# A change to a kernel

A Trainium2 kernel in Tile. Each change is traced through the code before it is run; then its result is given, and at the end why.

## The inputs

From the reference program:

~~~python
D_MODEL = 1024
BATCH = 1
SEQ = 1024
DEPTH = 1
DEC_BATCH = 8
DEC_SEQ = 4
PAST_LEN = 2048
PAGE_SIZE = 128
N_HEADS = 8
QK_NOPE = 64
QK_ROPE = 32
QK_HEAD = QK_NOPE + QK_ROPE
V_HEAD = 64
Q_LORA = 384
KV_LORA = 256
ROPE_THETA = 10000.0
Q_BLOCK = 128
D_CONV = D_MODEL // 2
CONV_WIDTH = 31
D_FF = -(-8 * D_MODEL // (3 * 256)) * 256
D_IN = 2 * D_CONV + Q_LORA + KV_LORA + QK_ROPE + 2 * D_MODEL
EPS = 1e-6
kernel_name = "conformer_conv_mla_gated_hybrid_step"
_drawn_inputs = setup_inputs
def setup_inputs(seed: int = 0) -> dict:
    key = jax.random.key(seed)
    ks = jax.random.split(key, 32)
    n_pages = PAST_LEN // PAGE_SIZE
    n_used = DEC_BATCH * n_pages
    n_phys = n_used + n_used // 4
    f32 = jnp.float32
    def w(k, shape, fan_in):
        return jax.random.normal(k, shape, f32) * (fan_in ** -0.5)
    def gain(k, shape):
        return 1.0 + 0.05 * jax.random.normal(k, shape, f32)
    page_table = jax.random.permutation(ks[5], n_phys)[:n_used].reshape(DEC_BATCH, n_pages).astype(jnp.int32)
    return {
        "x_prompt": jax.random.normal(ks[0], (BATCH, SEQ, D_MODEL), f32),
        "x_sample": jax.random.normal(ks[1], (DEC_BATCH, DEC_SEQ, D_MODEL), f32),
        "cache_kv_latent": jax.random.normal(ks[2], (DEPTH, n_phys, PAGE_SIZE, KV_LORA), f32),
        "cache_k_rope": jax.random.normal(ks[3], (DEPTH, n_phys, PAGE_SIZE, QK_ROPE), f32),
        "state_conv": 0.5 * jax.random.normal(ks[4], (DEPTH, DEC_BATCH, CONV_WIDTH - 1, D_CONV), f32),
        "page_table": page_table,
        "norm_mix_g": gain(ks[6], (DEPTH, D_MODEL)),
        "w_in": w(ks[7], (DEPTH, D_MODEL, D_IN), D_MODEL),
        "q_a_norm_g": gain(ks[8], (DEPTH, Q_LORA)),
        "w_uq": w(ks[9], (DEPTH, Q_LORA, N_HEADS * QK_HEAD), Q_LORA),
        "kv_a_norm_g": gain(ks[10], (DEPTH, KV_LORA)),
        "w_uk": w(ks[11], (DEPTH, KV_LORA, N_HEADS, QK_NOPE), KV_LORA),
        "w_uv": w(ks[12], (DEPTH, KV_LORA, N_HEADS, V_HEAD), KV_LORA),
        "q_norm_g": gain(ks[13], (DEPTH, QK_NOPE + QK_ROPE // 2)),
        "k_norm_g": gain(ks[14], (DEPTH, QK_NOPE + QK_ROPE // 2)),
        "w_o_mla": w(ks[15], (DEPTH, N_HEADS * V_HEAD, D_MODEL), N_HEADS * V_HEAD),
        "conv_w": w(ks[16], (DEPTH, CONV_WIDTH, D_CONV), CONV_WIDTH),
        "conv_b": 0.02 * jax.random.normal(ks[17], (DEPTH, D_CONV), f32),
        "conv_ln_g": gain(ks[18], (DEPTH, D_CONV)),
        "conv_ln_b": 0.02 * jax.random.normal(ks[19], (DEPTH, D_CONV), f32),
        "w_conv_out": w(ks[20], (DEPTH, D_CONV, D_MODEL), D_CONV),
        "w_out": w(ks[21], (DEPTH, D_MODEL, D_MODEL), D_MODEL),
        "norm_ffn_g": gain(ks[22], (DEPTH, D_MODEL)),
        "w_gate": w(ks[23], (DEPTH, D_MODEL, D_FF), D_MODEL),
        "w_up": w(ks[24], (DEPTH, D_MODEL, D_FF), D_MODEL),
        "w_down": w(ks[25], (DEPTH, D_FF, D_MODEL), D_FF),
    }
def setup_inputs(seed=0):
    import zlib
    import numpy as np
    out = dict(_drawn_inputs(seed))
    spreads = {}
    factors = {'cache_kv_latent': 2.683,
     'cache_k_rope': 5.086,
     'q_a_norm_g': 8.0,
     'q_norm_g': 8.0,
     'k_norm_g': 8.0,
     'conv_b': 4.168,
     'conv_ln_g': 2.938,
     'conv_ln_b': 8.0}
    for name, (base, spread) in spreads.items():
        noise = np.random.default_rng([zlib.crc32(name.encode()), seed]).standard_normal(out[name].shape)
        drawn = base * np.exp(spread * noise) if base else spread * noise
        out[name] = __import__('jax').numpy.asarray(drawn.astype(out[name].dtype))
    for name, factor in factors.items():
        out[name] = (out[name] * factor).astype(out[name].dtype)
    return out
~~~

## The kernel

This version passes the check below. Parts that the changes do not touch are left out, as marked.

~~~python
import math
from contextlib import ExitStack
import numpy as np
import concourse.bass as bass
import concourse.tile as tile
from concourse import bass_isa, mybir
from concourse.masks import make_identity
F32 = mybir.dt.float32
F32R = mybir.dt.float32r
I32 = mybir.dt.int32
AF = mybir.ActivationFunctionType
ALU = mybir.AluOpType
# ... lines 13 to 17 left out
NP_ = 1024
# ... lines 19 to 23 left out
H = 8
DN, DR, DH, DV = 64, 32, 96, 64
QL, KL = 384, 256
# ... lines 27 to 34 left out
def f(ap):
    return ap.bitcast(F32)
def build(tc, a, o, upto="Z", dbg=None):
    nc = tc.nc
    live = []
    V, S, G, TE, SP = nc.vector, nc.scalar, nc.gpsimd, nc.tensor, nc.sync
# ... lines 41 to 60 left out
    def split(hi, lo, src, eng=None):
        S.copy(hi, src)
        (eng or V).tensor_tensor(out=lo, in0=src, in1=f(hi), op=ALU.subtract)
    def rsqrt(r, v, t):
        V.tensor_scalar(out=r.bitcast(I32), in0=v.bitcast(I32), scalar1=-0.5, scalar2=1597463007.0, op0=ALU.mult, op1=ALU.add)
        for _ in range(3):
            V.scalar_tensor_tensor(out=t, in0=r, scalar=-0.5, in1=r, op0=ALU.mult, op1=ALU.mult)
            V.tensor_tensor(t, t, v, ALU.mult)
            V.scalar_tensor_tensor(out=r, in0=t, scalar=1.5, in1=r, op0=ALU.add, op1=ALU.mult)
            yield
# ... lines 71 to 79 left out
    csT = cp.tile([P, 2, NS], F32, name="csT")
# ... lines 81 to 136 left out
        G.tensor_tensor(out=st[:n, 2:3], in0=st[:n, 1:2], in1=nhalf[:n, 0:1], op=ALU.pow)
# ... lines 138 to 158 left out
        G.tensor_tensor(out=st2[:n, 4:6], in0=st2[:n, 2:4], in1=nhalf[:n, 0:2], op=ALU.pow)
# ... lines 160 to 164 left out
        G.tensor_tensor(out=pr[:n, 1, :], in0=pr[:n, 0, :], in1=cc[:n, i, :], op=ALU.mult)
        G.tensor_tensor(out=pr[:n, 2, 0:16], in0=pr[:n, 0, 16:32], in1=ss[:n, i, 0:16], op=ALU.mult)
        G.tensor_tensor(out=pr[:n, 2, 16:32], in0=pr[:n, 0, 0:16], in1=ss[:n, i, 16:32], op=ALU.mult)
        G.tensor_tensor(out=pe_all[:n, i, :], in0=pr[:n, 1, :], in1=pr[:n, 2, :], op=ALU.add)
# ... lines 169 to 176 left out
    def back(i):
# ... lines 178 to 186 left out
        if i == 8:
            S.copy(csT, p2[:, 0:2, :n])
    pw = psa.tile([P, 4, P], F32, tag="u", name="pw", bufs=2)
    for _ in range(20):
# ... lines 191 to 334 left out
    def adv(k):
        for _ in range(k):
# ... lines 337 to 352 left out
    def ln_b(q):
        cs = slice(q * CH, (q + 1) * CH)
        V.tensor_tensor(y[:, :, cs], y[:, :, cs], lnp[q][:, :CH].unsqueeze(1).to_broadcast([P, 4, CH]), ALU.subtract)
# ... lines 356 to 367 left out
        G.tensor_tensor(out=st[:, 1], in0=st[:, 0], in1=nhalf[:SUB, 0:4], op=ALU.pow)
        lnp[q] = pb.tile([SUB, 4, P], F32, tag="lnrb", name="lnrb", bufs=1)
        V.tensor_copy(lnp[q], st[:, 1].unsqueeze(2).to_broadcast([SUB, 4, P]))
    def ln_c(q):
        cs = slice(q * CH, (q + 1) * CH)
        pr = psb.tile([P, 512], F32, tag="s", name="ps", bufs=8)
        for j in range(4):
            TE.transpose(pr[:, j * SUB:(j + 1) * SUB], lnp[q][:, j], ident[:SUB, :SUB])
        V.tensor_tensor(y[:, :, cs], y[:, :, cs], pr[:, :CH].unsqueeze(1).to_broadcast([P, 4, CH]), ALU.mult)
        for c2 in range(2):
            sz = pb.tile([P, 2, CH], F32, tag="up", name="sz", bufs=2)
            for c in (2 * c2, 2 * c2 + 1):
                g_, b_ = gsm[:, 4 + c:5 + c], gsm[:, 8 + c:9 + c]
                S.activation(sz[:, c % 2], y[:, c, cs], AF.Sigmoid, scale=g_, bias=b_)
                V.tensor_scalar(out=y[:, c, cs], in0=y[:, c, cs], scalar1=g_, scalar2=b_, op0=ALU.mult, op1=ALU.add)
            ys = y[:, 2 * c2:2 * c2 + 2, cs]
            V.tensor_tensor(ys, ys, sz, ALU.mult)
            split(cvh[:, 2 * c2:2 * c2 + 2, cs], cvl[:, 2 * c2:2 * c2 + 2, cs], ys)
    gates = iter(range(1, 16))
    def g(k=0, then=None):
        gate(next(gates), then)
        adv(k)
    glu(0)
    glu(1)
    adv(27)
    g(9)
    glu(2)
    adv(18)
    g(9)
    g(9)
    glu(3)
    adv(18)
    for _ in range(6):
        g(9)
    adv(1000)
    for q in range(NCH):
        ln_a(q)
    g()
    g()
    def mean(q):
        ln_mm(q)
        ln_b(q)
    def var(q):
        ln_var(q)
        if q:
            ln_c(q - 1)
    g(then=mean)
    g(then=var)
    g(then=lambda q: q == 0 and ln_c(2))
    w_c = [wload(wp, a["w_conv_out"][0, :, 0:2 * P], 4, 2 * P)]
    g()
    psb.release()
    pb.release()
    hp.release()
    usp.release()
    if stop("B"):
        return
    fpre = pool("fpre", side="right")
    qab = fpre.tile([P, 512], F32, tag="f0", name="qab").rearrange("p (k h q) -> p k h q", k=2, h=H)
    qpe = fpre.tile([P, 264], F32, tag="f1", name="qpe")[:, 0:256].rearrange("p (h q) -> p h q", h=H)
    sN = fpre.tile([P, 264], F32, tag="f2", name="sN")[:NS, 0:256].rearrange("p (b h t) -> p b h t", b=NB, h=H)
    idx = fpre.tile([P, NB], I32, name="idx")
    idx2 = fpre.tile([P, 2, NB], I32, name="idx2")
    qkv = pool("qkv", side="right")
# ... lines 432 to 438 stand in the diff
        wl = dp.tile([P, kb, n], F32R, name=name + "l")
        for k in range(kb):
            m = n if n <= 512 else n // 2
            for c0 in range(0, n, m):
                wr = dq.tile([P, 512], F32, tag="wnr", name="wnr", bufs=2)
                SP.dma_start(wr[:, :m], src[k * P:(k + 1) * P, c0:c0 + m])
                split(wh[:, k, c0:c0 + m], wl[:, k, c0:c0 + m], wr[:, :m], G)
        return wh, wl
    def ck(i):
        t = vhl[:, 4 + i // 2].rearrange("p h a d -> p (h a d)")[:, i % 2 * 512:(i % 2 + 1) * 512]
        return t.rearrange("p (a k q) -> p a k q", a=2, k=2)
    def d_splitk(i):
        split(ck(i)[:, 0], ck(i)[:, 1], cT[:, 3:5, i * P:(i + 1) * P])
    cqs = {}
    def d_splitq(i):
        n, t0 = tok(i), i * P
        ch = dq.tile([P, 3, P], F32R, tag="ch", name="ch", bufs=3)
        cl = dq.tile([P, 3, P], F32R, tag="cl", name="cl", bufs=3)
        split(ch[:, :, :n], cl[:, :, :n], cT[:, 0:3, t0:t0 + n])
        cqs[i] = (ch, cl)
    psc = pool("psc", space=PSUM)
    sgs = []
    corder = [(2 * m2 + e, q) for m2 in range(4) for q in range(NCH) for e in range(2)]
    def c_in():
        m, q = corder[len(sgs)]
        sgs.append(kn[:, len(sgs) % 8].rearrange("p h d -> p (h d)")[:, :CH])
        SP.dma_start(sgs[-1], sg_d[m, :, q * CH:(q + 1) * CH])
    for _ in range(4):
        c_in()
    for m2 in range(4):
        if m2 < 3:
            w_c.append(wload(wp, a["w_conv_out"][0, :, (m2 + 1) * 2 * P:(m2 + 2) * 2 * P], 4, 2 * P, G))
        if m2 == 1:
            wuq = wnat(dq, a["w_uq"][0], 3, H * DH, "wuq")
        if m2 == 2:
            wuk = wnat(dq, a["w_uk"][0].rearrange("c h d -> c (h d)"), 2, H * DN, "wuk")
            gq = dq.tile([P, DH], F32, name="gq")
            gk = dq.tile([P, DH], F32, name="gk")
            for gt, nm in ((gq, "q_norm_g"), (gk, "k_norm_g")):
                SP.dma_start(gt[:, 0:80], a[nm][0].partition_broadcast(P))
                SP.dma_start(gt[:, 80:96], a[nm][0, 64:80].partition_broadcast(P))
            V.scalar_tensor_tensor(out=gq, in0=gq, scalar=-SCALE, in1=gk, op0=ALU.mult, op1=ALU.mult)
            d_splitq(8)
            d_splitq(0)
        if m2 == 3:
            for i in range(4):
                d_splitk(i)
            d_splitq(1)
            for i in range(4, 8):
                d_splitk(i)
        for n_ in range(6 * m2, 6 * m2 + 6):
            m, q = corder[n_]
            pq = tmm1(psc, w_c[m2], 4, m % 2 * P, cvh, cvl, q)
            sg = sgs[n_]
            V.tensor_tensor(sg, pq[:, :CH], sg, ALU.mult)
            if len(sgs) < 8 * NCH:
                c_in()
            SP.dma_start(m1_d[m, :, q * CH:(q + 1) * CH], sg)
    psc.release()
    cvp.release()
    wp.release()
    if stop("C"):
        return
    pd_ = pool("pd", side="right")
    psd = pool("psd", space=PSUM)
    wuv = wnat(pd_, a["w_uv"][0].rearrange("c h d -> c (h d)"), 2, H * DV, "wuv")
    pe2 = pd_.tile([P, NT], F32, name="pe2")
    pes = pd_.tile([P, NT, DR], F32, name="pes")
    S.activation(pes, pe_all, AF.Square)
    V.tensor_reduce(pe2, pes, AX.X, ALU.add)
    qs = pd_.tile([NS, H, DH], F32, name="qs")
    wukr = pd_.tile([P, 2, 512], F32, name="wukr")
    SP.dma_start(wukr, a["w_uk"][0].rearrange("(k p) h d -> p k (h d)", p=P))
    pts = pd_.tile([P, NB], I32, name="pts")
    for pg in range(NPG):
        SP.dma_start(pts[8 * pg:8 * pg + 8, :], a["page_table"][:, pg].partition_broadcast(8))
    sub = pd_.tile([P, NB], I32, name="sub")
    G.iota(sub, pattern=[[0, NB]], base=0, channel_multiplier=1)
    V.tensor_single_scalar(sub, sub, 7, op=ALU.bitwise_and)
    V.scalar_tensor_tensor(out=idx, in0=pts, scalar=8.0, in1=sub, op0=ALU.mult, op1=ALU.add)
    V.tensor_scalar(out=idx2[:, 0], in0=idx, scalar1=2.0, scalar2=None, op0=ALU.mult)
    V.tensor_scalar(out=idx2[:, 1], in0=idx, scalar1=2.0, scalar2=1.0, op0=ALU.mult, op1=ALU.add)
    pks, sts = {}, {}
    def d_qk(i):
        n = tok(i)
        ch, cl = cqs[i]
        if i == 8 or i % 2 == 0:
            sts[i // 2] = pd_.tile([P, 3, 2, 2, H], F32, tag="std", name="std", bufs=3)
        st, z = sts[i // 2], i % 2
        if i < 8:
            pk = pks[i] = psd.tile([P, 512], F32, tag="s", name="pk", bufs=4)
            mm3(pk[:n], range(2), lambda k: (ck(i)[:, 0, k], ck(i)[:, 1, k]),
                lambda k: (wuk[0][:, k, :], wuk[1][:, k, :]))
            sk = pd_.tile([P, H, DH], F32, tag="sqd", name="skd", bufs=3)
            S.activation(sk[:, :, 0:DN], pk.rearrange("p (h d) -> p h d", h=H), AF.Square)
            S.copy(kn[:, i, :, 0:DN], pk.rearrange("p (h d) -> p h d", h=H))
            V.tensor_reduce(st[:, 0, 1, z], sk[:, :, 0:DN], AX.X, ALU.add)
            V.tensor_scalar(out=st[:, 0, 1, z], in0=st[:, 0, 1, z], scalar1=pe2[:, i:i + 1], scalar2=None, op0=ALU.add)
            if i > 5:
                G.tensor_copy(kn[:, i, :, DN:], pe_all[:, i, :].unsqueeze(1).to_broadcast([P, H, DR]))
        pq = psd.tile([P, 2, 512], F32, tag="d", name="pq", bufs=2)
        for bk in range(2):
            mm3(pq[:n, bk, :384], range(3), lambda k: (ch[:, k, :n], cl[:, k, :n]),
                lambda k: (wuq[0][:, k, bk * 384:(bk + 1) * 384], wuq[1][:, k, bk * 384:(bk + 1) * 384]))
        qt = qn[:, i] if i < 8 else qs
        sq = pd_.tile([P, H, DH], F32, tag="sqd", name="sqd", bufs=3)
        S.activation(sq[:n].rearrange("p (b h) d -> p b (h d)", b=2), pq[:n, :, :384], AF.Square)
        S.copy(qt[:n].rearrange("p (b h) d -> p b (h d)", b=2), pq[:n, :, :384])
        V.tensor_reduce(st[:n, 0, 0, z], sq[:n], AX.X, ALU.add)
        r1 = pd_.tile([P, 2, H, DR], F32, tag="r1", name="r1", bufs=2)
        G.tensor_tensor(out=r1[:n, 0], in0=qt[:n, :, DN:], in1=cc[:n, i, :].unsqueeze(1).to_broadcast([n, H, DR]), op=ALU.mult)
        G.tensor_tensor(out=r1[:n, 1, :, 0:16], in0=qt[:n, :, DN + 16:], in1=ss[:n, i, 0:16].unsqueeze(1).to_broadcast([n, H, 16]), op=ALU.mult)
        G.tensor_tensor(out=r1[:n, 1, :, 16:32], in0=qt[:n, :, DN:DN + 16], in1=ss[:n, i, 16:32].unsqueeze(1).to_broadcast([n, H, 16]), op=ALU.mult)
        G.tensor_tensor(out=qt[:n, :, DN:], in0=r1[:n, 0], in1=r1[:n, 1], op=ALU.add)
    def d_stats(j):
# ... lines 554 to 561 stand in the diff
        r = [sts[i // 2][:n, 2, w, i % 2] for w in range(2)]
        qt = qn[:, i] if i < 8 else qs
        V.tensor_tensor(qt[:n], qt[:n], r[0].unsqueeze(2).to_broadcast([n, H, DH]), ALU.mult)
        if i == 8:
            V.tensor_tensor(qs, qs, gq[:n].unsqueeze(1).to_broadcast([n, H, DH]), ALU.mult)
            return
        G.tensor_tensor(out=kn[:, i, :, 0:DN], in0=kn[:, i, :, 0:DN],
                        in1=r[1].unsqueeze(2).to_broadcast([P, H, DN]), op=ALU.mult)
        G.tensor_tensor(out=kn[:, i, :, DN:], in0=pe_all[:, i, :].unsqueeze(1).to_broadcast([P, H, DR]),
                        in1=r[1].unsqueeze(2).to_broadcast([P, H, DR]), op=ALU.mult)
    def d_v(i):
        pvv = psd.tile([P, 512], F32, tag="s", name="pvv", bufs=4)
        mm3(pvv, range(2), lambda k: (ck(i)[:, 0, k], ck(i)[:, 1, k]), lambda k: (wuv[0][:, k, :], wuv[1][:, k, :]))
        split(vhl[:, i, :, 0, :], vhl[:, i, :, 1, :], pvv.rearrange("p (h d) -> p h d", h=H))
    def s_prep():
        qsn = pd_.tile([NS, H, DN], F32, name="qsn")
        G.tensor_copy(qsn, qs[:, :, 0:DN])
        qrp = pd_.tile([NS, H, 4, DR], F32, name="qrp")
        V.tensor_copy(qrp, qs[:, :, DN:].unsqueeze(2).to_broadcast([NS, H, 4, DR]))
        wukT = pd_.tile([P, 4, KL], F32, name="wukT")
        yield
        for p in range(4):
            pt = psd.tile([P, 512], F32, tag="s", name="ptw", bufs=4)
            for k in range(2):
                TE.transpose(pt[:, k * P:(k + 1) * P], wukr[:, k, p * P:(p + 1) * P], ident)
            S.copy(wukT[:, p], pt[:, 0:KL])
        qsT = pd_.tile([P, 4, 2, NS], F32, name="qsT")
        G.memset(qsT, 0.0)
        yield
        pt = psd.tile([P, 512], F32, tag="s", name="ptq", bufs=4)
        for p in range(4):
            TE.transpose(pt[:, p * NS:(p + 1) * NS], qsn[:, 2 * p:2 * p + 2, :].rearrange("p h d -> p (h d)"), ident[:NS, :NS])
        for e in range(2):
            ps4 = pt[e * DN:(e + 1) * DN, 0:P].rearrange("p (c q) -> p c q", c=4)
            S.copy(qsT[e * DN:(e + 1) * DN, :, e, :], ps4)
        pq = psd.tile([P, 512], F32, tag="s", name="pqp", bufs=4)
        for h in range(H):
            TE.transpose(pq[:, h * NS:(h + 1) * NS], qrp[:, h].rearrange("p j r -> p (j r)"), ident[:NS, :NS])
        V.tensor_copy(qpe, pq[:, 0:256].rearrange("p (h q) -> p h q", h=H))
        yield
        pq = psd.tile([P, 512], F32, tag="s", name="pqa", bufs=4)
        for k in range(2):
            for p in range(4):
                TE.matmul(pq[:, k * 256 + p * 64:k * 256 + (p + 1) * 64], wukT[:, p, k * P:(k + 1) * P],
                          qsT[:, p].rearrange("p e q -> p (e q)"), start=True, stop=True)
        V.tensor_copy(qab.rearrange("p k h q -> p (k h q)"), pq)
        yield
        peTn = pd_.tile([DR, NS], F32, name="peTn")
        pt = psd.tile([P, 512], F32, tag="s", name="ptn", bufs=4)
        TE.transpose(pt[:DR, :NS], pe_all[:NS, 8, :], ident[:NS, :NS])
        S.copy(peTn, pt[:DR, :NS])
        mN = pd_.tile([NS, NS], F32, name="mN")
        G.memset(mN, 0.0)
        G.affine_select(out=mN, in_=mN, compare_op=ALU.is_ge, fill=-BIG, base=0, pattern=[[1, NS]], channel_multiplier=-1)
        G.affine_select(out=mN.rearrange("p (b t) -> p b t", b=NB), in_=mN.rearrange("p (b t) -> p b t", b=NB),
                        compare_op=ALU.is_ge, fill=-BIG, base=0, pattern=[[-4, NB], [0, TN]], channel_multiplier=1)
        yield
        pkn = psd.tile([P, 2, 512], F32, tag="d", name="pkn", bufs=2)
        for k in range(2):
            TE.matmul(pkn[:NS, 0, :], csT[:, k, :], wukr[:, k, :], start=(k == 0), stop=(k == 1))
        for k in range(2):
            TE.matmul(pkn[:NS, 1, :256], csT[:, k, :], qab[:, k].rearrange("p h q -> p (h q)"), start=(k == 0), stop=False)
        TE.matmul(pkn[:NS, 1, :256], peTn, qpe[:DR].rearrange("p h q -> p (h q)"), start=False, stop=True)
        sqn = pd_.tile([NS, H, DN], F32, name="sqn")
        S.activation(sqn, pkn[:NS, 0, :].rearrange("p (h d) -> p h d", h=H), AF.Square)
        sn = pd_.tile([NS, 4, H], F32, name="sn")
        V.tensor_reduce(sn[:, 0], sqn, AX.X, ALU.add)
        pen2 = pd_.tile([NS, DR], F32, name="pen2")
        pen1 = pd_.tile([NS, 1], F32, name="pen1")
        S.activation(pen2, pe_all[:NS, 8, :], AF.Square, accum_out=pen1)
        V.tensor_scalar(out=sn[:, 1], in0=sn[:, 0], scalar1=pen1, scalar2=1.0 / DH, op0=ALU.add, op1=ALU.mult)
        V.tensor_scalar(out=sn[:, 1], in0=sn[:, 1], scalar1=EPS, scalar2=None, op0=ALU.add)
        G.tensor_tensor(out=sn[:, 2], in0=sn[:, 1], in1=nhalf[:NS, 0:H], op=ALU.pow)
        sN1 = pd_.tile([NS, H, NS], F32, name="sN1")
        V.tensor_tensor(sN1, pkn[:NS, 1, :256].rearrange("p (h q) -> p h q", h=H), sn[:, 2].unsqueeze(2).to_broadcast([NS, H, NS]), ALU.mult)
        V.tensor_tensor(sN1, mN.unsqueeze(1).to_broadcast([NS, H, NS]), sN1, ALU.subtract)
        V.tensor_copy(sN.rearrange("p b h t -> p h b t"), sN1.rearrange("p h (b t) -> p h b t", b=NB))
    sp = s_prep()
    S.activation(pd_.tile([P, 1], F32, name="exp0"), nhalf[:, 0:1], AF.Exp)
    d_qk(8)
    d_stats(4)
    for i in range(8):
        if i > 0 and i + 1 < 8:
            d_splitq(i + 1)
        d_qk(i)
        if i == 0:
            d_post(8)
            next(sp)
        elif i % 2:
            d_stats(i // 2)
        else:
            d_post(i - 2)
            d_post(i - 1)
        if i > 1:
            d_v(i - 2)
            next(sp, None)
        if i == 3:
            pgq = psd.tile([P, 512], F32, tag="s", name="pgq", bufs=4)
            TE.transpose(pgq[:DH, 0:P], gq, ident)
            S.copy(gqT, pgq[:DH, 0:1])
    next(sp, None)
    d_v(6)
    d_v(7)
    psd.release()
    pd_.release()
    dq.release()
    ctp.release()
    if stop("D"):
        return
    atp = pool("atp")
    att = atp.tile([P, 4, NP_], F32, name="att")
    pfx = pool("pfx")
    craw0 = pfx.tile([P, 8, KL], F32, name="craw0")
    peN0 = pfx.tile([P, NPG, DR], F32, name="peN0")
    panh = pfx.tile([P, 2, 2, 288], F32R, name="panh")
    panl = pfx.tile([P, 2, 2, 288], F32R, name="panl")
    pv3 = [t.rearrange("p k g c -> p (k g) c") for t in (panh, panl)]
    qahi = pfx.tile([P, 512], F32R, name="qahi")
    qphi = pfx.tile([P, 256], F32R, name="qphi")
    bds = [[pfx.tile([P, 4, NS], F32R, name=n) for n in ("bdh0", "bdl0")]]
# ... lines 682 to 688 stand in the diff
    rop_v = a["cache_k_rope"][0].rearrange("n (s t) c -> (n s) (t c)", t=16)
    pe_ = pool("pe", side="right")
    pse = pool("pse", space=PSUM)
    mask = pe_.tile([P, NP_], F32, name="mask")
    with tc.high_priority(offset=400):
        G.memset(mask[:, NP_ - P:], 0.0)
        mk = G.affine_select(out=mask[:, NP_ - P:], in_=mask[:, NP_ - P:], compare_op=ALU.is_ge, fill=BIG, base=0, pattern=[[-1, P]], channel_multiplier=1)
    sq_ = {b: {} for b in range(NB)}
    def f_rope(b, t):
        sq_[b]["peN"] = t
        G.indirect_dma_start(out=t.rearrange("p g r -> p (g r)"), out_offset=None, in_=rop_v,
                             in_offset=bass.IndirectOffsetOnAxis(ap=idx[:, b:b + 1], axis=0))
    def f_lat(b, e, t):
        G.indirect_dma_start(out=t.rearrange("p g c -> p (g c)"), out_offset=None, in_=lat_v,
                             in_offset=bass.IndirectOffsetOnAxis(ap=idx2[:, e, b:b + 1], axis=0))
        sq_[b].setdefault("cr", []).append(t)
    def f_panel(b):
        c0 = 272 * (b % 2)
        for src, pan in ((f(qahi), pv3[0]), (qab.rearrange("p k h q -> p (k h q)"), pv3[1])):
            qsrc = src.rearrange("p (kh b t) -> p kh b t", b=NB, t=TN)[:, :, b, :].rearrange("p (g h) t -> p g h t", h=4)
            S.copy(pan[:, :, c0:c0 + 16].rearrange("p g (h t) -> p g h t", h=4), qsrc)
    def f_bd(b, w):
        qb = (f(qphi), qpe.rearrange("p h q -> p (h q)"))[w].rearrange("p (h b t) -> p b h t", b=NB, t=TN)[:, b]
        for j in range(4):
            js = slice(32 * j, 32 * j + 32)
            S.copy(bds[b % 2][w][js, j].rearrange("p (h t) -> p h t", h=H), qb[js])
    def f_first(n_):
        if n_ == PA:
            wukr = pe_.tile([P, NP_], F32, tag="sm", name="wukr", bufs=2)
# ... lines 718 to 724 stand in the diff
        if n_ == BA:
            f_parts()
            f_panel(0)
            f_bd(0, 0)
            f_bd(0, 1)
    qks = {}
    def e_prep(h, w, g_):
        src, nm = ((qn, "q"), (kn, "k"))[w]
        th = pe_.tile([DH, 512], F32R, tag=nm + "h", name=nm + "h", bufs=2 + w)
        tl = pe_.tile([DH, 512], F32R, tag=nm + "l", name=nm + "l", bufs=2 + w)
        pt = pse.tile([P, 4, P], F32, tag="t", name="pt", bufs=3)
        for j in range(4):
            TE.transpose(pt[:DH, j, :], src[:, g_ * 4 + j, h, :], ident)
        pp = pt[:DH].rearrange("p j q -> p (j q)")
        if w:
            split(th, tl, pp)
        else:
            S.activation(th, pp, AF.Copy, scale=gqT)
            V.scalar_tensor_tensor(out=tl, in0=pp, scalar=gqT, in1=f(th), op0=ALU.mult, op1=ALU.subtract)
        qks[h, w, g_] = (th, tl)
    prs, pts_, at = {}, {}, {}
    def e_score(h, i):
        qh, ql = qks[h, 0, i // 4]
        n = P * (i + 1)
        ps_ = pse.tile([P, NP_], F32, tag="S", name="ps_", bufs=2)
        qc = slice(i % 4 * P, (i % 4 + 1) * P)
        for g_ in range(i // 4 + 1):
            kh, kl = qks[h, 1, g_]
            m = min(512, n - g_ * 512)
            d = ps_[:, g_ * 512:g_ * 512 + m]
            TE.matmul(d, qh[:, qc], kh[:, :m], start=True, stop=False)
            TE.matmul(d, qh[:, qc], kl[:, :m], start=False, stop=False)
            at["PE"] = TE.matmul(d, ql[:, qc], kh[:, :m], start=False, stop=True).ins
        st = pe_.tile([P, 3], F32, tag="ste", name="ste", bufs=6)
        sm = pe_.tile([P, NP_], F32, tag="sm", name="sm", bufs=2)
        x = V.tensor_tensor_reduce(out=sm[:, :n], in0=ps_[:, :n], in1=mask[:, NP_ - n:], scale=1.0, scalar=BIG,
                                   op0=ALU.add, op1=ALU.min, accum_out=st[:, 0:1])
        at.setdefault("DVE", x.ins)
        pr = pe_.tile([P, NP_], F32, tag="pr", name="pr", bufs=5)
        at["ACT"] = S.activation(pr[:, :n], sm[:, :n], AF.Exp, scale=-1.0, bias=st[:, 0:1], accum_out=st[:, 1:2]).ins
        V.reciprocal(st[:, 2:3], st[:, 1:2])
        at["POOL"] = G.tensor_tensor(out=pr[:, :n], in0=pr[:, :n], in1=st[:, 2:3].to_broadcast([P, n]), op=ALU.mult).ins
        prs[h, i] = pr
    def e_trans(h, i):
        c, e = i // 2, i % 2
        if e == 0:
            nk = 6 + 2 * (c % 2)
            PTh = pe_.tile([P, nk, 256], F32R, tag=f"PTh{nk}", name="PTh", bufs=1)
            PTl = pe_.tile([P, nk, 256], F32R, tag=f"PTl{nk}", name="PTl", bufs=1)
            if c == 0:
                G.memset(f(PTh[:, 1, 0:P]), 0.0)
                G.memset(f(PTl[:, 1, 0:P]), 0.0)
            pts_[h, c] = (PTh, PTl)
        PTh, PTl = pts_[h, c]
        pr = prs[h, i]
        for j0 in range(0, i + 1, 4):
            gn = min(4, i + 1 - j0)
            pt = pse.tile([P, 4, P], F32, tag="t", name="pt", bufs=3)
            for j in range(gn):
                TE.transpose(pt[:, j, :], pr[:, (j0 + j) * P:(j0 + j + 1) * P], ident)
            split(PTh[:, j0:j0 + gn, e * P:(e + 1) * P], PTl[:, j0:j0 + gn, e * P:(e + 1) * P], pt[:, :gn, :])
    def e_pv(h, c):
        PTh, PTl = pts_[h, c]
        po = pse.tile([P, 512], F32, tag="o", name="po", bufs=1)
        nj = 2 * c + 2
        order = [0, nj - 1] + list(range(1, nj - 1))
        for x, j in enumerate(order):
            qs_ = slice(P if j == nj - 1 and c else 0, 256)
            hi = (po[:, qs_], vhl[:, j, h].rearrange("p a d -> p (a d)"), PTh[:, j, qs_])
            lo = (po[:DV, qs_], vhl[:, j, h, 0, :], PTl[:, j, qs_])
            for z, (d, l, r) in enumerate((lo, hi) if x else (hi, lo)):
                TE.matmul(d, l, r, start=(x == 0 and z == 0), stop=(x == nj - 1 and z == 1))
        to = pe_.tile([DV, 256], F32, tag="to", name="to", bufs=2)
        S.copy(to, po[DV:P, 0:256])
        b = (h % 2) * DV
        V.tensor_tensor(att[b:b + DV, h // 2, c * 256:(c + 1) * 256], po[:DV, 0:256], to, ALU.add)
    flat = [(h, i) for h in range(H) for i in range(8)]
    AH = 4
    with tc.high_priority(offset=400):
        e_prep(0, 0, 0)
        e_prep(0, 1, 0)
        S.activation(mask[:, 0:NP_ - P].rearrange("p (j q) -> p j q", j=7), ident.unsqueeze(1).to_broadcast([P, 7, P]), AF.Copy, scale=0.0)
# ... lines 807 to 812 stand in the diff
                    eng.tensor_tensor(out=t[:, i], in0=t[:, i], in1=rr3[:, w, i % 2].unsqueeze(2).to_broadcast([P, H, DH]), op=ALU.mult)
    with tc.issue_after(at["PE"]):
        e_prep(0, 0, 1)
        e_prep(0, 1, 1)
    pw = pse.tile([P, 512], F32, tag="o", name="po", bufs=1)
    with tc.issue_after(at["PE"]):
        for _ in range(4):
            TE.matmul(pw, vhl[:, 0, 0].rearrange("p a d -> p (a d)"), vhl[:, 0, 0:4].rearrange("p h a d -> p (h a d)"), start=True, stop=True)
    ahead = {1: (0, 0), 2: (1, 0), 3: (1, 1), 4: (0, 1)}
    LA, BA, PA = 8, 24, 40
    for n_, (h, i) in enumerate(flat):
        with tc.issue_after(at["ACT"]), tc.issue_after(at["POOL"]):
            f_first(n_)
        if i in ahead and h + 1 < H:
            e_prep(h + 1, *ahead[i])
        if n_ + AH < len(flat):
            e_score(*flat[n_ + AH])
        e_trans(h, i)
        if n_ > 1 and i % 2 == 1:
            ph, pi = flat[n_ - 2]
            e_pv(ph, pi // 2)
    e_pv(H - 1, 3)
    pse.release()
    pe_.release()
    qkv.release()
    if stop("E"):
        return
    xp = pool("xp", side="right")
    xT = xp.tile([P, 8, T], F32, name="xT")
    wfx = pool("wfx", side="right")
    def whl():
        return [wfx.tile([P, 512], F32R, tag=t, name=t, bufs=3) for t in ("wh", "wl")]
    pfT = pool("pfT", side="right")
    pfM = pool("pfM", side="right")
    pfS = pool("pfS", side="right")
    pfB = pool("pfB", side="right")
    psf = pool("psf", space=PSUM)
    peN1 = pfM.tile([P, NPG, DR], F32, name="peN1")
    craw1 = pfT.tile([P, 8, KL], F32, name="craw1")
    craw2 = pfM.tile([P, 8, KL], F32, name="craw2")
    craws = (craw0, craw1, craw2)
    f_lat(0, 1, craw1)
    bds.append([pfS.tile([P, 4, NS], F32R, name=n) for n in ("bdh1", "bdl1")])
    for t in bds[1]:
        G.memset(f(t), 0.0)
    def f_nat(b, pg):
        s = sq_[b]
        e, j = divmod(pg, 8)
        z = (2 * b + e) % 3
        if j == 0:
            pn = pfT if z == 1 else pfB
            nh = pn.tile([P, 8, KL + 2], F32R, tag=f"cNh{z}", name=f"cNh{z}", bufs=1)
            nl = pn.tile([P, 8, KL], F32R, tag=f"cNl{z}", name=f"cNl{z}", bufs=1)
            G.memset(f(nh[:, :, KL:KL + 2]), 1.0)
            s["nt", e] = (nh, nl)
        nh, nl = s["nt", e]
        craw = s["cr"][e]
        S.copy(nh[:, j, 0:KL], craw[:, j])
        G.tensor_tensor(out=nl[:, j], in0=craw[:, j], in1=f(nh[:, j, 0:KL]), op=ALU.subtract)
        s.setdefault("nat", []).append((nh[:, j], nl[:, j], P))
    def f_pe(b):
# ... lines 874 to 926 left out
    def f_norm(b, p0, p1):
# ... lines 928 to 935 left out
        for _ in rsqrt(rr, ssf, rt):
# ... lines 937 to 945 left out
                               in1=rr.unsqueeze(2).to_broadcast([P, n * H, TN]), op0=ALU.mult, op1=ALU.mult)
        last = p1 == NPG
        V.tensor_reduce(s["mx"][:, 2 if p0 else 0, :], sa[:, p0:p1 + last].rearrange("p g q -> p q g"), AX.X, ALU.max)
        if p0:
            V.tensor_tensor(s["mx"][:, 0, :], s["mx"][:, 0, :], s["mx"][:, 2, :], ALU.max)
        yield
    def f_max1(b):
        s = sq_[b]
        pt = psf.tile([P, 512], F32, tag="o", name="ptm", bufs=2)
        TE.transpose(pt[:NS, 0:P], s["mx"][:, 0, :], ident)
        m1 = pfB.tile([NS, 1], F32, tag="m1", name="m1", bufs=2)
        V.tensor_reduce(m1, pt[:NS, 0:P], AX.X, ALU.max)
        s["mb"] = pfB.tile([NS, P], F32, tag="mb", name="mb", bufs=1)
        S.copy(s["mb"], m1.to_broadcast([NS, P]))
    def f_max2(b):
        s = sq_[b]
        s["pm"] = psf.tile([P, 512], F32, tag="o", name="pm", bufs=2)
        s["pmt"] = TE.transpose(s["pm"][:, 0:NS], s["mb"], ident[:NS, :NS]).ins
    def f_soft(b, parts=((0, NPG + 1),)):
        s = sq_[b]
        sa, pm = s["sa"], s["pm"]
        phl = pfB.tile([P, NPG + 1, 2, NS], F32R, tag="phl", name="phl", bufs=2)
        for p0, p1 in parts:
            sp = sa[:, p0:p1]
            V.tensor_tensor(sp, sp, pm[:, 0:NS].unsqueeze(1).to_broadcast([P, p1 - p0, NS]), ALU.subtract)
            S.activation(sp, sp, AF.Exp)
            S.copy(phl[:, p0:p1, 0, :], sp)
            V.tensor_tensor(phl[:, p0:p1, 1, :], sp, f(phl[:, p0:p1, 0, :]), ALU.subtract)
        s["phl"] = phl
    def f_pv(b, p0, p1):
        s = sq_[b]
        phl = s["phl"]
        if p0 == 0:
            s["po"] = psf.tile([P, 512], F32, tag="o", name="po", bufs=2)
        po = s["po"]
        pages = s["nat"] + [(cnh, cnl, NS)]
        for pg in range(p0, p1):
            nh, nl, kk = pages[pg]
            hi = (po[:64, 0:KL + 2], phl[:kk, pg].rearrange("p a q -> p (a q)"), nh)
            lo = (po[:32, 0:KL], phl[:kk, pg, 0, :], nl)
            for z, (d, l, r) in enumerate((hi, lo) if pg == 0 else (lo, hi)):
                TE.matmul(d, l, r, start=(pg == 0 and z == 0), stop=(pg == NPG and z == 1))
        if p1 <= NPG:
            return
        to = pfT.tile([P, NPG, DR], F32, tag="pes", name="tof", bufs=1).rearrange("p g r -> p (g r)")[:NS, 0:KL + 2]
        S.copy(to, po[32:64, 0:KL + 2])
        V.tensor_tensor(to, po[:32, 0:KL + 2], to, ALU.add)
        ri = pfB.tile([NS, 1], F32, tag="ri", name="ri", bufs=2)
        V.reciprocal(ri, to[:, KL:KL + 1])
        bs = (b % 4) * 32
        S.activation(olat[bs:bs + 32, b // 4, :], to[:, 0:KL], AF.Copy, scale=ri)
    oT = pfB.tile([P, 2, H, NS], F32, name="oT")
    olat = pfB.tile([P, 2, KL], F32, name="olat")
    cnh = pfB.tile([NS, KL + 2], F32R, name="cnh")
    cnl = pfB.tile([NS, KL], F32R, name="cnl")
    split(cnh[:, 0:KL], cnl, csn)
    G.memset(f(cnh[:, KL:KL + 2]), 1.0)
    xts = {}
    def x_load(i, z):
        xt = craws[z].rearrange("p (e t) c -> p e (t c)", e=2)
        if i < 8:
            SP.dma_start(xt, a["x_prompt"][0, i * P:(i + 2) * P, :].rearrange("(e p) d -> p e d", p=P))
# ... lines 1008 to 1014 stand in the diff
        for j in range(8):
            TE.transpose(pt[:, j // 4, (j % 4) * P:(j % 4) * P + n], xts[i][:n, j * P:(j + 1) * P], ident[:n, :n])
        (V.tensor_copy if i in XV else S.copy)(xT[:, :, i * P:i * P + n], pt.rearrange("p g (j q) -> p (g j) q", j=4)[:, :, :n])
    f_pe(0)
    f_tr(0, 0)
    f_tr(0, 1)
    f_pe2(0)
    flat = [(b, pg) for b in range(NB) for pg in range(NPG)]
    NA, PA_ = 4, 8
    norm = iter(())
    FL0, FL1 = 5, 13
    for n_, (b, pg) in enumerate(flat):
        last = b + 1 == NB
        if n_ + 2 < len(flat):
            f_tr(*flat[n_ + 2])
        f_mm(b, pg)
        with tc.issue_after(sq_[b]["at"]):
            if not last or pg < 12:
                if n_ >= NA:
                    f_nat(*flat[n_ - NA])
            else:
                for k in ((8, 9), (10, 11), (12, 13), (14, 15))[pg - 12]:
                    f_nat(b, k)
            if pg == 8 and not last:
                f_panel(b + 1)
            if pg in (9, 10) and not last:
                f_bd(b + 1, pg - 9)
        if pg == FL0 and not last:
            f_rope(b + 1, (peN0, peN1)[(b + 1) % 2])
            f_lat(b + 1, 0, craws[(2 * b + 2) % 3])
        if pg == FL1 and not last:
            f_lat(b + 1, 1, craws[(2 * b + 3) % 3])
        if b > 0:
            if pg < 4:
                next(norm)
            if pg == 4:
                f_max1(b - 1)
            if pg == 5:
                f_max2(b - 1)
                f_soft(b - 1)
            if pg >= PA_ and not (last and pg > 11):
                f_pv(b - 1, 2 * (pg - PA_), 2 * (pg - PA_) + (2 if pg < 15 else 3))
        if not last:
            if pg == 11:
                f_pe(b + 1)
            if pg == 12:
                f_pe2(b + 1)
            if pg == NPG - 1:
                norm = f_norm(b, 0, NPG)
        else:
            if pg == 5:
                wuvr = pfT.tile([P, 2, 512], F32, tag="pthl", name="wuvr", bufs=1)
                SP.dma_start(wuvr, a["w_uv"][0].rearrange("(k p) h d -> p k (h d)", p=P))
                x_load(0, 1)
                wor = [t.rearrange("p (k j) r -> p k (j r)", k=4) for t in (peN0, peN1)]
                for e in range(2):
                    SP.dma_start(wor[e], a["w_o_mla"][0, :, e * P:(e + 1) * P].rearrange("(k p) c -> p k c", p=P))
            if pg == 9:
                x_tr(0)
                x_tr(1)
                x_load(4, 1)
            if pg == 12:
                x_load(2, 2)
                for _ in f_norm(b, 0, 12):
                    pass
    for _ in f_norm(NB - 1, 12, NPG):
        pass
# ... lines 1082 to 1097 left out
    with tc.issue_after(sq_[NB - 1]["pmt"]):
# ... lines 1099 to 1103 left out
    for _ in range(8):
# ... lines 1105 to 1163 left out
    def sums(u, part):
        w = src[u]
        if part == 0:
            w[7], w[6] = rawtile(), rawtile()
            V.tensor_tensor(out=w[7], in0=w[1], in1=w[5], op=ALU.subtract)
            G.tensor_tensor(out=w[5], in0=w[5], in1=w[4], op=ALU.add)
            V.tensor_tensor(out=w[6], in0=w[5], in1=w[1], op=ALU.subtract)
        else:
            w[3] = rawtile()
            G.tensor_tensor(out=w[3], in0=w[2], in1=w[6], op=ALU.subtract)
# ... lines 1174 to 1182 left out
    def pieces(t):
        if isinstance(t, list):
            ps = [(x[:, 0:2 * P], slice(2 * P * n_, 2 * P * (n_ + 1))) for n_, x in enumerate(t)]
        elif len(t.shape) == 3:
# ... lines 1187 to 1190 left out
    def issue(n_):
        while len(ops_) <= min(n_, len(oseq) - 1):
            u, x = oseq[len(ops_)]
            if (u, x) in place:
                hi, lo = place[u, x]()
            else:
                hi, lo = whl()
            eng = (V, G)[len(ops_) % 2]
            (hp_, hb), (lp_, lb) = pieces(hi), pieces(lo)
            for (h_, c), (l_, _) in zip(hp_, lp_):
                S.copy(h_, src[u][x][:, c])
                eng.tensor_tensor(out=l_, in0=src[u][x][:, c], in1=f(h_), op=ALU.subtract)
# ... lines 1203 to 1243 left out
    for q in range(NCH):
        cs = slice(q * CH, min((q + 1) * CH, NP_))
        for c in range(4):
            split(ath[:, c, cs], atl[:, c, cs], att[:, c, cs])
# ... lines 1248 to 1270 left out
    B = {}
# ... lines 1272 to 1300 left out
        G.tensor_tensor(out=st[:, 1], in0=st[:, 0], in1=nhalf[:SUB, 0:3], op=ALU.pow)
# ... lines 1302 to 1304 left out
    def norm_c(c):
# ... lines 1306 to 1313 left out
        def fin(n_, m, x, eng):
            hi, lo = [B[n_][:, z, m, qs_] for z in range(2)]
            S.copy(hi, x)
            eng.tensor_tensor(out=lo, in0=x, in1=f(hi), op=ALU.subtract)
        ts = {}
        def first(m, t):
# ... lines 1320 to 1323 left out
            G.tensor_tensor(out=t1, in0=b12, in1=l11, op=ALU.subtract)
            G.tensor_tensor(out=t1, in0=t1, in1=h11, op=ALU.subtract)
# ... lines 1326 to 1328 left out
        def second(m):
            b12, b22, t1 = ts[m][0:3]
            V.tensor_tensor(out=b12, in0=b22, in1=b12, op=ALU.subtract)
            V.tensor_tensor(out=t1, in0=b22, in1=t1, op=ALU.subtract)
# ... lines 1333 to 1359 left out
    def norm_d(c, m):
        qs_ = slice(c % 2 * CQ, (c % 2 + 1) * CQ)
        h2_, l2_, h21, l21 = [f(B[n_][:, z, m, qs_]) for n_ in (6, 2) for z in range(2)]
        hi, lo = [B[4][:, z, m, qs_] for z in range(2)]
# ... lines 1364 to 1368 left out
        G.tensor_tensor(out=t, in0=t, in1=l21, op=ALU.subtract)
        G.tensor_tensor(out=t, in0=t, in1=h21, op=ALU.subtract)
        S.copy(hi, t)
        V.tensor_tensor(out=lo, in0=t, in1=f(hi), op=ALU.subtract)
    def go(w, n):
        for _ in range(n):
# ... lines 1375 to 1433 left out
    def d_sums(g_, p):
        a11, a12, a21, a22 = [dw[g_, p, i, j] for i in range(2) for j in range(2)]
        for eng, o_, x, y_, op, n_ in ((G, a11, a11, a21, ALU.subtract, 2), (G, a21, a21, a22, ALU.add, 0),
                                       (V, a22, a22, a11, ALU.subtract, 1), (G, a12, a12, a22, ALU.subtract, 3)):
# ... lines 1438 to 1441 left out
    def product(u, n_, q, ahead):
        hi, lo = operand(u, n_, ahead)
        pt = bank()[:, :CQ]
        qs_ = slice(q * CQ, (q + 1) * CQ)
        mm3(pt, range(4), lambda k: (hi[k], lo[k]), lambda k: (B[n_][:, 0, k, qs_], B[n_][:, 1, k, qs_]))
        t = tmps.setdefault((u, q), {})
        def into(i, n, x, op=ALU.add):
# ... lines 1449 to 1462 left out
            for eng, o_, x, y_, op_, n2 in ((V, b22, b22, b12, ALU.subtract, 7), (V, b12, b12, b11, ALU.subtract, 5),
                                            (G, b11, b22, b11, ALU.add, 6), (G, b21, b11, b21, ALU.subtract, 4)):
# ... lines 1465 to 1480 left out
        elif n_ == 4:
            into(1, 0, t[3], ALU.subtract)
# ... lines 1483 to 1485 left out
    ct = [ctile(F32) for _ in range(8)]
    def eight(q, i, x):
# ... lines 1488 to 1490 left out
        for z, (j, b_) in enumerate(zip(w, x)):
            hi, lo = operand(u0, ((1, 2), (5, 4))[i][j], 0)
            mm3(pt, range(4), lambda k: (hi[k], lo[k]), lambda k: (B[b_][:, 0, k, qs_], B[b_][:, 1, k, qs_]),
# ... lines 1494 to 1560 left out
    DB = {}
# ... lines 1562 to 1564 left out
    def d_bl(n, get=lambda: ctile(F32)):
        while len(dbt) < min(n, len(dbs)):
            xi, k = dbs[len(dbt)]
            ts = [get() for _ in range(2)]
# ... lines 1569 to 1571 left out
    def d_b(n):
        while len(DB) < min(n, len(dbs)):
            x, ts = dbs[len(DB)], dbt[len(DB)]
            hi, lo = slots[len(DB) % 22]
            for q in range(2):
                qs_ = slice(q * CQ, (q + 1) * CQ)
                S.copy(hi[:, qs_], ts[q])
                V.tensor_tensor(out=lo[:, qs_], in0=ts[q], in1=f(hi[:, qs_]), op=ALU.subtract)
            DB[x] = (hi, lo)
# ... lines 1581 to 1594 left out
    def d_w(n):
        while len(dwo) < min(n, len(dws)):
            n_ = len(dwo)
            w = dwr[n_]
            m = w.shape[1]
            hi, lo = [t[:, 0:m] for t in (whl() if n_ % 9 < 3 else slots[22 + n_ % 9 - 3])]
            S.copy(hi, w)
            V.tensor_tensor(out=lo, in0=w, in1=f(hi), op=ALU.subtract)
            dwo.append((hi, lo))
# ... lines 1604 to 1609 left out
    bk = [bank() for _ in range(8)]
# ... lines 1611 to 1620 left out
    def d_mm(pt, xi, p, m, q, k):
        hi, lo = dwo[(2 * xi + p) * 6 + k // 2]
# ... lines 1623 to 1625 left out
        mm3(pt[:, :CQ], (0,), lambda _: (hi[:, c], lo[:, c]), lambda _: (bh[:, qs_], bl[:, qs_]), k == 0, k == NF2 - 1)
    TO = {1: ((0, 0), (0, 1), (1, 0), (1, 1)), 2: ((0, 0),), 6: ((0, 1), (1, 0), (1, 1)), 7: ((1, 0), (1, 1)),
          4: ((1, 0),), 5: ((0, 1), (1, 1)), 3: ((0, 1),)}
    def d_add(pt, x, p, m, q):
        for i, n in TO[x]:
            mo, cs = 4 * i + 2 * p + m, slice((2 * n + q) * CQ, (2 * n + q + 1) * CQ)
            V.tensor_tensor(xT[:, mo, cs], xT[:, mo, cs], pt[:, :CQ], ALU.subtract if x == 4 else ALU.add)
# ... lines 1633 to 1694 left out
def kernel(**inputs):
# ... lines 1696 to 1702 left out
    for n, v in host.items():
        arrays[f"in_{n}"] = v
        a[n] = nc.dram_tensor(f"in_{n}", v.shape, mybir.dt.from_np(v.dtype), kind="ExternalInput").ap()
    for n, shape in _OUTS:
        o[n] = nc.dram_tensor(f"out_{n}", shape, F32, kind="ExternalOutput").ap()
# ... lines 1708 to 1710 left out
    return tuple(r.results[0][f"out_{n}"] for n, _ in _OUTS)
~~~

## The check

Each version is built for the chip and then run in the instruction-level simulator with its race detector on. The run must end, and the outputs must be finite and agree with the reference within bounds. A version can fail by a data race, a semaphore race, a deadlock, NaN or inf, wrong values, a read of memory that it has not written, or a refusal by the build. The simulator fills memory that was never written with NaN and refuses most reads of bytes that still belong to an earlier tile. Tile gives a tile its slot at its first write; tiles of one tag take their slots in the order in which the code first writes them, while other ready work may be reordered; a deadlock over slots is found when the kernel is built. The race detector takes semaphore waits and drains, with what follows from them, as order. Queue order serves between TensorE's matmuls and transposes, except in the row-tile case below; on another engine it does not order a compute instruction's write after an earlier compute instruction's read, whatever the distance. It also counts as data races, when nothing orders them, two engines on one PSUM bank and 32-partition quadrant, reads included; two matmuls from different row tiles of one tiling mode into one bank and quadrant; and two Pool instructions in which different Q7 cores both read or both write the same 16 partitions, the cores being counted from each operand's start partition. A wait on an engine's compute instruction covers its earlier compute instructions. Most reads of SBUF or PSUM bytes last written under another tensor's name are refused, padding included.

## Change 1, to the kernel above

~~~diff
--- before.py
+++ after.py
@@ -432,7 +432,7 @@
     qn = qkv.tile([P, 8, H, DH], F32, name="qn")
     kn = qkv.tile([P, 8, H, DH], F32, name="kn")
     vhl = qkv.tile([P, 8, H, 2, DV], F32R, name="vhl")
-    rr3 = csT[:, 0].rearrange("p (w z h) -> p w z h", w=2, z=2)
+    rr3, rv3 = [csT[:, z].rearrange("p (w z h) -> p w z h", w=2, z=2) for z in range(2)]
     dq = pool("dq", side="right")
     def wnat(dp, src, kb, n, name):
         wh = dp.tile([P, kb, n], F32R, name=name + "h")
@@ -554,8 +554,10 @@
         n = P if j < 4 else NS
         st = sts[j]
         t, v, r = (st[:n, x] if j < 4 else st[:n, x, 0, 0] for x in range(3))
+        if j == 3:
+            v = rv3
         V.tensor_scalar(out=v, in0=t, scalar1=1.0 / DH, scalar2=EPS, op0=ALU.mult, op1=ALU.add)
-        for _ in rsqrt(rr3 if j == 3 else r, v, t):
+        for _ in rsqrt(r, v, t) if j < 3 else ():
             pass
     def d_post(i):
         n = tok(i)
@@ -682,7 +684,8 @@
     def f_parts():
         for hi, v in ((qahi, qab.rearrange("p k h q -> p (k h q)")), (qphi, qpe.rearrange("p h q -> p (h q)"))):
             S.copy(hi, v)
-            G.tensor_tensor(out=v, in0=v, in1=f(hi), op=ALU.subtract)
+            for c in range(0, v.shape[1], 256):
+                G.tensor_tensor(out=v[:, c:c + 256], in0=v[:, c:c + 256], in1=f(hi[:, c:c + 256]), op=ALU.subtract)
         for t in bds[0]:
             G.memset(f(t), 0.0)
     lat_v = a["cache_kv_latent"][0].rearrange("n (s t) c -> (n s) (t c)", t=8)
@@ -718,7 +721,8 @@
             SP.dma_start(wukr.rearrange("p (k c) -> p k c", k=2), a["w_uk"][0].rearrange("(k p) h d -> p k (h d)", p=P))
             wv = wukr.rearrange("p (k g c) -> p (k g) c", k=2, g=2)
             S.copy(pv3[0][:, :, 16:272], wv)
-            G.tensor_tensor(out=pv3[1][:, :, 16:272], in0=wv, in1=f(pv3[0][:, :, 16:272]), op=ALU.subtract)
+            for k in range(4):
+                G.tensor_tensor(out=pv3[1][:, k, 16:272], in0=wv[:, k], in1=f(pv3[0][:, k, 16:272]), op=ALU.subtract)
         if n_ == LA:
             f_rope(0, peN0)
             f_lat(0, 0, craw0)
@@ -807,6 +811,9 @@
         for n_ in range(AH):
             e_score(*flat[n_])
         at0 = at["DVE"]
+        with tc.issue_after(at0):
+            for _ in rsqrt(rr3, rv3, att[:, 3, 0:2 * 2 * H].rearrange("p (w z h) -> p w z h", w=2, z=2)):
+                pass
         for i in (6, 7):
             for eng, t, w in ((V, qn, 0), (G, kn, 1)):
                 with tc.issue_after(at0), tc.issue_after(mk.ins):
@@ -1008,7 +1015,7 @@
         else:
             SP.dma_start(xt[:NS, 0], a["x_sample"].rearrange("b t d -> (b t) d"))
         xts[i], xts[i + 1] = xt[:, 0], xt[:, 1]
-    XV = (5, 7)
+    XV = (6, 7)
     def x_tr(i):
         n = tok(i)
         pt = psf.tile([P, 2, 512], F32, tag="d", name="ptx", bufs=2)
~~~

### Trace

1. Hunks, in order.
- Hunk 1: `rr3, rv3` become views of `csT[:, 0]` and `csT[:, 1]`, each [P, 2, 2, 8] over 32 columns.
- Hunk 2, `d_stats`: for `j == 3` `v` is redirected to `rv3`, and the `rsqrt` loop becomes conditional on `j < 3`. It touches `sts[j]`, tag "std".
- Hunk 3, `f_parts`: the Pool subtract is cut into 256-column chunks on `qab`, `qpe`, `qahi`, `qphi`.
- Hunk 4, `f_first`: the Pool subtract into `pv3[1]` is cut into four, over `k`.
- Hunk 5: after the first four `e_score` calls, `rsqrt(rr3, rv3, att[:, 3, 0:32])` runs behind `at0`.
- Hunk 6: `XV` goes from (5, 7) to (6, 7). It picks the engine that evacuates `ptx` in `x_tr`.

2. Hunk 1: is `csT[:, 1]` still needed when it is overwritten? The printed readers are `TE.matmul(pkn[:NS, 0, :], csT[:, k, :], ...)` and the one beside it for 256 columns, both in the last segment of `s_prep`. The generator has five bare yields, so six segments. `next(sp)` runs at i = 0, then once each at i = 2, 3, 4, 5, 6. The sixth call, at i = 6, traces the `csT` matmuls. `d_stats(3)` is called at i = 7, since `i % 2` is true and `i // 2` is 3. The write to `rv3` is therefore traced after those reads, and Tile adds the write-after-read wait. Any `csT` reader in left-out lines cannot be seen. For size, NS = 32 and 2*2*8 = 32, so the rearrange fits.

3. Hunk 2, the operands for j = 3. `t = st[:n, 0]` is [P, 2, 2, 8]. `V.tensor_scalar(out=v, in0=t, ...)` writes `rv3` of the same shape, all in SBUF, which is legal on VectorE. Its inputs `st[:, 0, w, z]` are written by `d_qk(6)` and `d_qk(7)` for w = 0, 1 and z = 0, 1, through the two `V.tensor_reduce` lines and the `pe2` add. That part holds.

4. Hunk 2, the loop line: `for _ in rsqrt(r, v, t) if j < 3 else ():`. The conditional covers the whole iterable, so the empty tuple is walked whenever `j < 3` is false. By value of j:
- j = 0, 1, 2: `rsqrt(r, v, t)` runs and `r = st[:n, 2]` is written.
- j = 3: nothing runs here, which hunk 5 is meant to make up.
- j = 4: does it occur? Yes: `d_qk(8)` is followed by `d_stats(4)` ahead of the loop. There `4 < 3` is false, so `rsqrt` is skipped here also.

In the old line, `rsqrt(rr3 if j == 3 else r, v, t)` ran for j = 4 and wrote `r = st[:n, 2, 0, 0]`.

5. Does anything else write `sts[4][:, 2]`? `d_qk(8)` makes the tile, because `i == 8` satisfies the condition, with [P, 3, 2, 2, H]. The `i < 8` block is skipped, so its only write to `st` is `V.tensor_reduce(st[:n, 0, 0, z], sq[:n], AX.X, ALU.add)`, plane 0. `d_stats(4)` writes `v = st[:n, 1, 0, 0]`, plane 1. Plane 2 has no writer. The body of `d_stats` is printed whole, from `n = P if j < 4 else NS` down to `pass`, so no hidden line fills it. Hunk 5's call writes only `rr3` and `att`.

6. Who reads it? At i = 0 the loop calls `d_post(8)`. There `r = [sts[i // 2][:n, 2, w, i % 2] for w in range(2)]` gives `sts[4][:32, 2, 0, 0]` as `r[0]`, and `V.tensor_tensor(qt[:n], qt[:n], r[0].unsqueeze(2).to_broadcast([n, H, DH]), ALU.mult)` with `qt = qs` reads it at once. It is not dead code: `qs` feeds `qsn`, `qrp`, then `qpe`, `qab` and every sample query. The bytes read are 8 floats on 32 partitions of a fresh "std" slot. Either they were never written, or a tile of a released pool last wrote them. Both are the unwritten or stale read that the check refuses. No order of scheduling supplies a value.

7. Hunk 3: `qab` flattened is [P, 512], so c = 0 and 256; `qpe` flattened is [P, 256], so c = 0. Each chunk reads and writes its own columns in place. All operands here start at partition 0, so each Q7 core keeps to its own 16 partitions, as the Trainium skill's GPSIMD page states, and these neighbouring Pool instructions share no partition across cores. All operands are in SBUF.

8. Hunk 4: `wv[:, k]` is [P, 256], and `pv3[1][:, k, 16:272]` and its high twin are 256 wide. k = 0..3 covers the former 4 x 256 block exactly.

9. Hunk 5: `rsqrt` first writes `r` from `v`, then `t` before reading `t`, so the `att` scratch is written before it is read. `v` is `rv3`, written in `d_stats(3)`. The real `att[64:128, 3]` and `att[0:64, 3]` writes come only from `e_pv` for h = 6, 7, also on VectorE and traced later. The scaling of `qn[:, 6:8]` and `kn[:, 6:8]` by `rr3` is traced after it, and `e_prep(0, 0, 1)` after that. The first four scores use rows 0 to 3 only. `at0` is a VectorE instruction, so the edge to it stays on one queue with no cycle shown.

10. Hunk 6: tile 5 moves to ScalarE and tile 6 to VectorE. Both engines may read PSUM, and `xT` columns are disjoint per i. The bank handover stays Tile's through `ptx`.

11. Weighing: hunks 1, 3, 4, 5 and 6 show no fault in the printed lines. Hunk 2 drops the reciprocal root for the sample tile j = 4, and `d_post(8)` reads its plane 2 on every schedule. The build has no evident reason to refuse, since each operand is legal and the tile has its slot from the plane 0 write. NaN or wrong values in the outputs would be the consequence if the read itself were let through. The forecast is a read of unwritten or stale memory at `d_post(8)`, ahead of any wrong output.

Verdict before the run: it reads memory that it has not written, or goes out of bounds (chance of passing: 2 in 100).

### Result

The version read memory that it had not written, or went out of bounds.

~~~text
RuntimeError: Attempt to read data for sbuf tensor std_4091 (id: 311) accessed memory that's potentially conflicting with
  - cvh_1195 (line 275, 
~~~

## Trying a fix

Steps 4 to 6 of the trace found this fault. The message's sbuf tensor std_4091 is the tile sts[4], whose plane 2 d_post(8) reads; cvh_1195, the earlier tile it conflicts with, left its bytes there. The message is cut after "line 275,". A repair must run rsqrt for j = 4.

~~~diff
--- before.py
+++ after.py
@@ -558,5 +558,5 @@
             v = rv3
         V.tensor_scalar(out=v, in0=t, scalar1=1.0 / DH, scalar2=EPS, op0=ALU.mult, op1=ALU.add)
-        for _ in rsqrt(r, v, t) if j < 3 else ():
+        for _ in rsqrt(r, v, t) if j != 3 else ():
             pass
     def d_post(i):
~~~

With j != 3 the sample tile gets its reciprocal root in d_stats(4) as before the change, so plane 2 is written before d_post(8) reads it, while j = 3 still waits for the later call on rr3 and rv3. No tile or space is added. The remaining risk is a second fault hidden by the first: a left-out reader of csT[:, 1], the att scratch, or the order around at0. The printed lines show none. Chance of passing: 85 in 100.

The patched version passed the check.

The run confirms that `j != 3` removes the refused read and that the change with all its hunks then passes; no hunk was tested alone, and the patched version was not run on a chip. The patch cures the fault: plane 2 of `sts[4]` gets its value again in `d_stats(4)`. It gives up nothing of the change, since the root for `j == 3` still runs later, on `rr3` and `rv3`.

## Why change 1 failed

The deciding rule, that most reads of bytes last written under another tensor's name are refused, comes from the check. Before the change the old line called `rsqrt` for every `j`, so plane 2 was written before `d_post(8)` on each path. A chip would be harmed too: by the code, the sample queries would be scaled by whatever those bytes held (not run).

The trace in hindsight. The forecast was right. Steps 4 to 6 decided it, and they hold. Recounted: five bare yields make six segments, and `next(sp)` at i = 0, 2, 3, 4, 5, 6 reaches the sixth at i = 6, before `d_stats(3)` at i = 7; 32 columns equal 2*2*8. The result settles step 6's doubt between unwritten and stale bytes: they had belonged to an earlier tile. The patched version keeps the other hunks and passes, which agrees with steps 7 to 10 finding no fault there, though it tests none of them alone. Step 2 left open readers of `csT` in left-out lines; the passing run shows no conflict from one.

To carry over. When a loop or call is made conditional to exempt one index, evaluate the condition at every index the function is called with, including the odd one called outside the main loop, and find who then writes each value read later.
